# A change to a kernel

A Trainium2 kernel in Tile. Each change is traced through the code before it is run; then its result is given, and at the end why.

## The inputs

From the reference program:

~~~python
D_MODEL = 1024
BATCH = 1
SEQ = 1024
DEPTH = 2
N_EVEN = (DEPTH + 1) // 2
N_ODD = DEPTH // 2
RMS_EPS = 1e-6
A_WIDTH = D_MODEL
A_HEAD_DIM = 64
A_HEADS = A_WIDTH // A_HEAD_DIM
A_PATTERNS = ((128, 1), (512, 4), (2048, 16))
A_BLOCK = 128
B_WIDTH = D_MODEL
B_EXPAND = 128
B_HEADS = B_WIDTH // B_EXPAND
B_HEAD_DIM = B_WIDTH // B_HEADS
B_CHUNK = 64
EVEN_SIZES = (A_WIDTH, A_WIDTH, A_WIDTH, A_WIDTH, B_WIDTH, B_WIDTH, B_WIDTH, B_WIDTH)
EVEN_IN = sum(EVEN_SIZES)
EVEN_MIX = A_WIDTH + B_WIDTH
C_HEAD_K = 128
C_HEAD_V = 128
C_K_HEADS = D_MODEL // C_HEAD_K
C_V_HEADS = 2 * C_K_HEADS
C_KEY_WIDTH = C_K_HEADS * C_HEAD_K
C_VAL_WIDTH = C_V_HEADS * C_HEAD_V
C_CONV = 4
C_CHUNK = 64
C_CONV_CH = 2 * C_KEY_WIDTH + C_VAL_WIDTH
ODD_SIZES = (C_CONV_CH, C_VAL_WIDTH, C_V_HEADS, C_V_HEADS)
ODD_IN = sum(ODD_SIZES)
kernel_name = 'hybrid_dilated_hgrn2_gdn_trunk'
_drawn_inputs = setup_inputs
def setup_inputs(seed: int = 0) -> dict:
    key = jax.random.key(seed)
    ks = jax.random.split(key, 16)
    f32 = jnp.float32
    nrm = lambda k, shp, sc: jax.random.normal(k, shp, f32) * sc
    dt = jnp.exp(jax.random.uniform(ks[10], (N_ODD, C_V_HEADS), f32, math.log(1e-3), math.log(1e-1)))
    return {
        'x': nrm(ks[0], (BATCH, SEQ, D_MODEL), 1.0),
        'norm_w': 1.0 + nrm(ks[1], (DEPTH, D_MODEL), 0.02),
        'final_norm_w': 1.0 + nrm(ks[2], (D_MODEL,), 0.02),
        'even_w_in': nrm(ks[3], (N_EVEN, D_MODEL, EVEN_IN), D_MODEL ** -0.5),
        'even_w_out': nrm(ks[4], (N_EVEN, EVEN_MIX, D_MODEL), EVEN_MIX ** -0.5),
        'hgrn_lb_logits': nrm(ks[5], (N_EVEN, B_HEADS * B_EXPAND), 0.1),
        'hgrn_norm_w': 1.0 + nrm(ks[6], (N_EVEN, B_HEAD_DIM), 0.02),
        'odd_w_in': nrm(ks[7], (N_ODD, D_MODEL, ODD_IN), D_MODEL ** -0.5),
        'odd_conv_w': nrm(ks[8], (N_ODD, C_CONV, C_CONV_CH), C_CONV ** -0.5),
        'odd_dt_bias': jnp.log(jnp.expm1(dt)),
        'odd_a_log': jnp.log(jax.random.uniform(ks[9], (N_ODD, C_V_HEADS), f32, 1.0, 16.0)),
        'odd_norm_w': 1.0 + nrm(ks[11], (N_ODD, C_HEAD_V), 0.02),
        'odd_w_out': nrm(ks[12], (N_ODD, C_VAL_WIDTH, D_MODEL), C_VAL_WIDTH ** -0.5),
    }
def setup_inputs(seed=0):
    import zlib
    import numpy as np
    out = dict(_drawn_inputs(seed))
    spreads = {}
    factors = {'final_norm_w': 2.783, 'hgrn_norm_w': 5.788, 'odd_norm_w': 5.654}
    for name, (base, spread) in spreads.items():
        noise = np.random.default_rng([zlib.crc32(name.encode()), seed]).standard_normal(out[name].shape)
        drawn = base * np.exp(spread * noise) if base else spread * noise
        out[name] = jnp.asarray(drawn.astype(out[name].dtype))
    for name, factor in factors.items():
        out[name] = (out[name] * factor).astype(out[name].dtype)
    return out
~~~

## The kernel

This version passes the check below. Parts that the changes do not touch are left out, as marked.

~~~python
from contextlib import ExitStack
import numpy as np
import concourse.bass as bass
import concourse.tile as tile
from concourse import mybir
from concourse._compat import with_exitstack
F32 = mybir.dt.float32
F32R = mybir.dt.float32r
BF16 = mybir.dt.bfloat16
I32 = mybir.dt.int32
AF = mybir.ActivationFunctionType
ALU = mybir.AluOpType
PSUM = bass.MemoryType.PSUM
DRAM = bass.MemoryType.DRAM
P = 128
D = 1024
T = 1024
NT = T // P
KC = D // P
EPS = 1e-6
NW = 7
NFAR = 6
WG = 32 * NFAR + 256
C_ID = 0
C_G = C_ID + 128
C_TRI = C_G + WG
C_MS = C_TRI + 128
C_MA = C_MS + 128
C_LV = C_MA + 128
C_ID32 = C_LV + 5 * 16
C_T0 = C_ID32 + 32
C_ALL = C_T0 + 512
# ... lines 33 to 37 left out
    def count(dist):
        cnt = np.zeros(dist.shape, np.int64)
        for window, dil in ((128, 1), (512, 4), (2048, 16)):
            cnt += (dist >= 0) & (dist <= window) & (dist % dil == 0)
        return np.where(cnt > 0, 8.0 * np.log(np.maximum(cnt, 1)), -1e30)
    for n in range(NFAR):
        key = np.arange(32)[None, :] * 4 + a[:, None]
# ... lines 45 to 62 left out
def trunk_kernel(ctx: ExitStack, tc: tile.TileContext, x, ew, ewo, ow, owab, owo, nw, fnw, lbl, hnw,
# ... lines 64 to 66 left out
    cp = ctx.enter_context(tc.tile_pool(name="cp", bufs=1))
    wp = ctx.enter_context(tc.tile_pool(name="wp", bufs=3))
    hp = ctx.enter_context(tc.tile_pool(name="hp", bufs=1))
    dp = ctx.enter_context(tc.tile_pool(name="dp", bufs=1, space=DRAM))
    pp = ctx.enter_context(tc.tile_pool(name="pp", bufs=1, space=PSUM))
    BANKS = {"pj": 2, "a": 2, "b": 2, "c": 1, "d": 1}
    def bank(tag, shape, name):
        return pp.tile(shape, F32, name=name, tag=tag, bufs=BANKS[tag])
    ident = cp.tile([P, 128], F32, name="ident")
    epsc = cp.tile([P, 1], F32, name="epsc")
    dve.memset(epsc, EPS)
    def load_row(dst, row):
        nc.sync.dma_start(dst, bass.AP(tensor=row.tensor, offset=row.offset, ap=[[0, P], [1, row.shape[-1]]]))
# ... lines 80 to 84 left out
    def cut(src, hi, lo, name):
        raw = wp.tile([P, 512], F32, name=f"raw{name}", tag="raw", bufs=2)
        nc.sync.dma_start(raw, src)
        act.copy(hi, raw)
        dve.tensor_tensor(lo, raw, hi.bitcast(F32), op=ALU.subtract)
    def load_unit():
        i, (src, n) = next(queue, (0, (None, 0)))
        if src is owab:
            raw = wp.tile([P, KC * 32], F32, name="wab", tag="lo", bufs=NW)
# ... lines 94 to 96 left out
        for g in range(n):
            hi = wp.tile([P, 512], F32R, name=f"w{i}_hi{g}", tag="hi", bufs=NW)
            lo = wp.tile([P, 512], F32R, name=f"w{i}_lo{g}", tag="lo", bufs=NW)
# ... lines 100 to 102 left out
    ahead = []
    def unit(first=lambda: None):
        w = ahead.pop() if ahead else load_unit()
        first()
        ahead.append(load_unit())
        return w
    def by_k(w, n):
        m = 512 // n
        return [[z[:, k % m * n:k % m * n + n] for z in w[k // m]] for k in range(KC)]
    def mm3(ps, lh, ll, rh, rl, start, stop):
        pe.matmul(ps, lh, rh, start=start, stop=False)
        pe.matmul(ps, lh, rl, start=False, stop=False)
        pe.matmul(ps, ll, rh, start=False, stop=stop)
    def mix(main, fill, scale=1.0):
        debt = 0.0
        for need in main:
            debt += need * scale
            while debt > 0:
                did = next(fill, None)
                if did is None:
                    break
                debt -= did
    def blend(side, fill, scale=1.0):
        debt = 0.0
        for need, did in side:
            yield did
            debt += need * scale
            while debt > 0:
                did = next(fill, None)
                if did is None:
                    break
                debt -= did
                yield did
        yield from fill
    def drain(fill):
        for _ in fill:
            pass
    HN = {}
    def hn_tiles():
        for n in ("hi", "lo"):
            HN[n] = [hp.tile([P, 4, T], F32R, name=f"hn_{n}{i}", tag=f"{n}{i}") for i in range(2)]
    def hn(part, k, s):
        return HN[part][k // 4][:, k % 4, s]
    def rsqrt(y, x, tmp):
        dve.tensor_scalar(y.bitcast(I32), x.bitcast(I32), -0.5, 1597463007.0, op0=ALU.mult, op1=ALU.add)
        for _ in range(3):
            dve.scalar_tensor_tensor(tmp, x, -0.5, y, op0=ALU.mult, op1=ALU.mult)
            dve.tensor_tensor(tmp, tmp, y, op=ALU.mult)
            dve.scalar_tensor_tensor(y, tmp, 1.5, y, op0=ALU.add, op1=ALU.mult)
    def norm_stats(src, t, sm, scr, parts=1):
        ss = sm.tile([P, 2], F32, name=f"ss{t}", tag="ss", bufs=3)
# ... lines 154 to 159 left out
        sd = sm.tile([P, 1], F32, name=f"sd{t}", tag="sd", bufs=3)
        act.activation(sd, ss, AF.Sqrt, bias=epsc, scale=1.0 / D)
        rs = sm.tile([P, 1], F32, name=f"rs{t}", tag="rs", bufs=3)
        dve.reciprocal(rs, sd)
        return rs
    def norm_T(src, t, sm, nwb, xn):
        rs = norm_stats(src, t, sm, xn)
        dve.scalar_tensor_tensor(xn, src, rs, nwb, op0=ALU.mult, op1=ALU.mult)
        for h in range(2):
            ps = bank("a", [P, 4, 128], f"nt{t}_{h}")
            for c in range(4):
                pe.transpose(ps[:, c, :], xn[:, (4 * h + c) * 128:(4 * h + c + 1) * 128], ident)
            hi = HN["hi"][h][:, :, t * 128:(t + 1) * 128]
            act.copy(hi, ps)
            dve.tensor_tensor(HN["lo"][h][:, :, t * 128:(t + 1) * 128], ps, hi.bitcast(F32), op=ALU.subtract)
    def proj_cols(w, c, name, evac, halves=(0, 1), mid=None):
        w = by_k(w[2 * c:2 * c + 2], 128)
        for half in halves:
            ps = bank("pj", [P, 512], f"{name}_{half}")
            s = slice(half * 512, half * 512 + 512)
            for k, (hi, lo) in enumerate(w):
                mm3(ps, hi, lo, hn("hi", k, s), hn("lo", k, s), k == 0, k == KC - 1)
                if k == KC - 1:
                    if mid and half == 0:
                        mid()
                    evac(s, ps)
                if k % 2:
                    yield 1.3
    def proj_toks(w, name, evac, mid={}):
        w = by_k(w, 256)
        for t in range(NT):
            ps = bank("pj", [P, 256], f"{name}_{t}")
            s = slice(t * 128, t * 128 + 128)
            for k, (hi, lo) in enumerate(w):
                mm3(ps, hn("hi", k, s), hn("lo", k, s), hi, lo, k == 0, k == KC - 1)
                if k == KC - 1:
                    evac(t, ps)
                if k % 4 == 3:
                    yield 1.3
            if t in mid:
                mid[t]()
    def out_proj(groups, y_parts, hres, after, tags, lead=0.0):
        n_ = 0
        y = [y_parts(groups[0])]
        for g in groups:
            yh, yl = y.pop()
            w = unit(lambda: g < groups[-1] and y.append(y_parts(g + 1)))
            if lead and g == groups[0]:
                yield lead
            order = [(t, h) for t in range(NT) for h in range(2)]
            for t, half in order if g == 7 else sorted(order, key=lambda z: z[1]):
                s = slice(t * 128, t * 128 + 128)
                n = slice(half * 512, half * 512 + 512)
                ps = bank(tags[n_ % len(tags)], [P, 512], f"op{g}_{t}_{half}")
                n_ += 1
                for c in range(2):
                    mm3(ps, yh[c][:, s], yl[c][:, s], *w[2 * half + c], c == 0, c == 1)
                src, dst = hres(t, g)
                dve.tensor_tensor(dst[:, n], src[:, n], ps, op=ALU.add)
                if g == 7 and half:
                    after(t)
                yield 1.3
    def y_load(yh, yl, row):
        for c in range(2):
            for half in range(2):
                n = slice(half * 512, half * 512 + 512)
                cut(ymix[row + c * 128:row + c * 128 + 128, n], yh[c][:, n], yl[c][:, n], f"y{row}_{c}_{half}")
        return yh, yl
    def y_tile(tag, g):
        y = hp.tile([P, 2, 2, T], F32R, name=f"yp{tag}_{g}", tag=tag)
        return [y[:, 0, c, :] for c in range(2)], [y[:, 1, c, :] for c in range(2)]
    ymix = dp.tile([2 * D, T], F32, name="ymix")
    h1 = dp.tile([T, D], F32, name="h1")
    def even_layer(es):
        ep = es.enter_context(tc.tile_pool(name="ev", bufs=2))
        sm = es.enter_context(tc.tile_pool(name="evs", bufs=2))
        BIGS = {n: 2 for n in ("X0", "X1", "v", "sg", "y")}
        HGS = {"q": 2, "f": 2, "AT": 2, "tot": 2, "osb": 2, "kn": 1, "S": 1, "nwb": 1, "x": 2}
        WAY = {"nwb": 1, "yh": 2, "yl": 2, "xn": 2, "h4": 1, "h5": 1, "h6": 1, "h7": 1}
        pool_of = {}
        stage = ExitStack()
        def open_stage(name, tags=()):
            stage.close()
            p_ = stage.enter_context(tc.tile_pool(name=name, bufs=1))
            pool_of.clear()
            pool_of.update({t: (p_, n) for t, n in dict(tags).items()})
            pool_of.update({t: (ep, n) for t, n in BIGS.items()})
            return p_
        def big(tag, name, shape=(P, 1024), dt=F32):
            p_, n = pool_of[tag]
            return p_.tile(list(shape), dt, name=name, tag=tag, bufs=n)
        open_stage("hg", HGS)
        hn_tiles()
        xs = [big("osb", "x0")]
        warm = sm.tile([P, 2], F32, name="warm", bufs=1)
        act.activation(warm[:, 0:1], epsc, AF.Exp)
        nl = lbl.shape[0]
        lb, le, lm, ls, lb1 = (sm.tile([P, 8], F32, name=f"lb{i}", bufs=1) for i in range(5))
        lt = sm.tile([P, nl, 8], F32, name="lt", bufs=1)
# ... lines 259 to 285 left out
        masks = sm.tile([P, 5, 16], F32, name="lvm", bufs=1)
        nc.sync.dma_start(masks, cst[:, C_LV:C_LV + 80].rearrange("p (l c) -> p l c", l=5))
        id32 = sm.tile([P, 32], F32, name="id32", bufs=1)
        nc.sync.dma_start(id32, cst[:, C_ID32:C_ID32 + 32])
        hw = sm.tile([P, 1], F32, name="hw", bufs=1)
# ... lines 291 to 298 left out
            def ev_f(s, ps):
                act.activation(f[:, s], ps, AF.Sigmoid)
                act.activation(kt[:, s], ps, AF.Sigmoid, scale=-1.0)
# ... lines 302 to 311 left out
            def ev_v(t, ps):
                act.copy(v[:, t, :], ps[:, 0:128])
                act.activation(sg[:, t, :], ps[:, 128:256], AF.Sigmoid)
                dve.tensor_tensor(sg[:, t, :], ps[:, 128:256], sg[:, t, :], op=ALU.mult)
            yield from proj_toks(w, f"bi{b}", ev_v)
        INS = {}
        def hgrn_chain(b):
            q, qt, kt, f, v, sg = INS[b]
            AT = big("AT", f"AT{b}", (P, NT, 128))
            AD = sm.tile([P, NT, 32], F32, name=f"AD{b}", tag="ql")
# ... lines 322 to 386 left out
            S = big("S", f"bS{b}", (P, NT, 128))
# ... lines 388 to 399 left out
            ss = sm.tile([P, NT], F32, name=f"bss{b}", tag="bss")
            for h in range(2):
                ops = bank("b", [P, 4, 128], f"bops{b}_{h}")
                for c in range(4 * h, 4 * h + 4):
                    s = slice(c * 128, (c + 1) * 128)
                    pe.matmul(ops[:, c - 4 * h, :], AT[:, c, :], v[:, c, :], start=True, stop=c == 0)
                    if c:
                        pe.matmul(ops[:, c - 4 * h, :], qt[:, s], S[:, c - 1, :], start=False, stop=True)
                dve.tensor_copy(osb[:, 4 * h:4 * h + 4, :], ops)
                for c in range(4 * h, 4 * h + 4):
                    jk = sm.tile([P, 128], BF16, name=f"bj{b}_{c}", tag="bj")
                    act.activation(jk, ops[:, c - 4 * h, :], AF.Square, accum_out=ss[:, c:c + 1])
                yield 1.0
            sd = sm.tile([P, NT], F32, name=f"bsd{b}", tag="bsd")
            act.activation(sd, ss, AF.Sqrt, bias=epsc, scale=1.0 / 128)
            rs = sm.tile([P, NT], F32, name=f"brs{b}", tag="brs")
            dve.reciprocal(rs, sd)
            pool.tensor_tensor(sg, sg, rs[:, :, None].to_broadcast([P, NT, 128]), op=ALU.mult)
            pool.tensor_tensor(osb, osb, sg, op=ALU.mult)
            yield 7.0
            y = big("y", f"by{b}")
            for h in range(2):
                tp = bank("d", [P, 512], f"bt{b}_{h}")
                for c in range(4):
                    pe.transpose(tp[:, c * 128:(c + 1) * 128], osb[:, 4 * h + c, :], ident)
                act.activation(y[:, h * 512:h * 512 + 512], tp, AF.Copy, scale=hw)
            nc.sync.dma_start(ymix[D + b * 128:D + (b + 1) * 128, :], y)
        def attn_in(p):
            w = unit()
            q, k = big("X0", f"aq{p}"), big("X1", f"ak{p}")
            yield from proj_cols(w, 0, f"aq{p}", lambda s, ps: act.copy(q[:, s], ps))
            yield from proj_cols(w, 1, f"ak{p}", lambda s, ps: dve.tensor_copy(k[:, s], ps))
            w = unit()
            v = big("v", f"v{p}", (P, NT, 128))
            sg = big("sg", f"sg{p}", (P, NT, 128))
            INS[p] = [q, k, v, sg]
            def ev_v(t, ps):
                dve.tensor_copy(v[:, t, :], ps[:, 0:128])
                th = sm.tile([P, 128], F32, name=f"th{p}_{t}", tag="th")
                act.activation(th, ps[:, 128:256], AF.Tanh, scale=0.5)
                dve.scalar_tensor_tensor(sg[:, t, :], th, 1.0, ps[:, 128:256], op0=ALU.add, op1=ALU.mult)
            yield from proj_toks(w, f"av{p}", ev_v)
        def blocks(p):
            v = INS[p][2]
            V4 = at.tile([P, 4, NT, 128], F32, name=f"V4_{p}", tag="V4")
            for a in range(4):
                for b in range(4):
                    nc.sync.dma_start(V4[32 * a:32 * a + 32, b], v[32 * b:32 * b + 32])
            VF = at.tile([P, NFAR, 128], F32, name=f"VF{p}", tag="VF")
            vr = v.rearrange("(c a) t d -> a c t d", a=4)
            for a in range(4):
                nc.sync.dma_start(VF[32 * a:32 * a + 32], vr[a, :, 0:NFAR, :])
            return V4, VF
        def scores(p, i, den):
            q, k = INS[p][:2]
            qv = q.rearrange("p (t c a) -> p t a c", c=32, a=4)
            kv = k.rearrange("p (t c a) -> p t a c", c=32, a=4)
            far = max(i - 1, 0)
            w0 = WG - (256 + 32 * far if i else 128)
            n0 = 32 * NFAR if i else 32 * NFAR + 128
            S = [bank("a", [P, 512], f"S{p}_{i}_{e}") for e in range(2)]
            for a in range(4):
                r = slice(32 * a, 32 * a + 32)
                for e in range(2):
                    d = slice(64 * e, 64 * e + 64)
                    pe.matmul(S[e][r, n0:WG], qv[d, i, a, :], k[d, max(i - 1, 0) * 128:(i + 1) * 128], start=True, stop=True)
            for a in range(4):
                r = slice(32 * a, 32 * a + 32)
                for e in range(2 if far else 0):
                    d = slice(64 * e, 64 * e + 64)
                    pe.matmul(S[e][r, w0:n0], qv[d, i, a, :], kv[d, 0:far, a, :], start=True, stop=True)
            Pm = at.tile([P, 2, WG], F32, name=f"P{p}_{i}", tag="Pm", bufs=2)
            mx = sm.tile([P, 2], F32, name=f"mx{p}_{i}", tag="mx", bufs=3)
            for e in range(2):
                dve.tensor_tensor_reduce(Pm[:, e, w0:], S[e][:, w0:WG], G[:, w0:], 1.0, -3e38, op0=ALU.add, op1=ALU.max,
                                         accum_out=mx[:, e:e + 1])
            nmx = sm.tile([P, 2], F32, name=f"nm{p}_{i}", tag="nmx", bufs=3)
            dve.tensor_scalar(nmx, mx, -0.125, None, op0=ALU.mult)
            for e in range(2):
                act.activation(Pm[:, e, w0:], Pm[:, e, w0:], AF.Exp, bias=nmx[:, e:e + 1], scale=0.125,
                               accum_out=den[:, i, e:e + 1])
            return Pm, w0
        def turn(i, Pm, w0):
            dve.transpose(PB[:, :, i * WG + w0:(i + 1) * WG], Pm[:, :, w0:])
        def near(vb, o, j):
            n = 2 if j < NT - 1 else 1
            for b in range(4):
                s = j * WG + 32 * (NFAR + 4 + b)
                for a in range(4):
                    r = slice(32 * a, 32 * a + 32)
                    for e in range(2):
                        d = slice(64 * e, 64 * e + 64)
                        x = PB[r, e, s:s + 32]
                        if n == 2:
                            x = PB[r, e, s:s + 2 * (WG - 128)].rearrange("p (n x) -> p n x", n=2)[:, :, 0:32]
                        pe.matmul(o[a][d, 32 * j:32 * j + 32 * n], vb[0][r, b, j, d], x, start=j == 0 and b == 0,
                                  stop=False, skip_group_check=True)
        def distant(vb, o):
            for j in range(NFAR):
                s, n = (j + 2) * WG + 32 * (NFAR - 1), NFAR - j
                for a in range(4):
                    r = slice(32 * a, 32 * a + 32)
                    for e in range(2):
                        d = slice(64 * e, 64 * e + 64)
                        x = PB[r, e, s:s + n * (WG - 32)].rearrange("p (n x) -> p n x", n=n)[:, :, 0:32]
                        pe.matmul(o[a][d, 32 * (j + 2):256], vb[1][r, j, d], x, start=False, stop=j == NFAR - 1,
                                  skip_group_check=True)
        def weigh(p):
            sg, den = INS[p][3], DEN[p]
            rd = sm.tile([P, NT, 2], F32, name=f"rd{p}", tag="rd")
            rv = rd.rearrange("(c a) t e -> a c t e", a=4)
            for a in range(4):
                nc.sync.dma_start(rv[a], den[32 * a:32 * a + 32])
            dve.reciprocal(rd, rd)
            g = sg.rearrange("p t (e d) -> p t e d", e=2)
            pool.tensor_tensor(g, g, rd[:, :, :, None].to_broadcast([P, NT, 2, 64]), op=ALU.mult)
        def write(p):
            sg, o = INS[p][3], O[p]
            y = big("y", f"ay{p}")
            for h in range(2):
                tp = bank("a", [P, 512], f"gt{p}_{h}")
                for t in range(4):
                    pe.transpose(tp[:, t * 128:(t + 1) * 128], sg[:, 4 * h + t, :], ident)
                act.mul(y[:, h * 512:h * 512 + 512], tp, 0.5)
            yv = y.rearrange("p (t c a) -> p a t c", c=32, a=4)
            for a in range(4):
                dve.tensor_tensor(yv[:, a], o[a].rearrange("p (t c) -> p t c", c=32), yv[:, a], op=ALU.mult)
            nc.sync.dma_start(ymix[p * 128:(p + 1) * 128, :], y)
        def attn(p):
            DEN[p] = den = sm.tile([P, NT, 2], F32, name=f"den{p}", tag="den")
            for i in range(NT):
                if i == 2:
                    O[p] = [bank(t, [P, 256], f"o{p}_{n}") for n, t in enumerate("bbcd")]
                Pm, w0 = scores(p, i, den[:])
                if i > 1:
                    near(VB[p], O[p], i - 2)
                if i == 0 and p:
                    weigh(p - 1)
                yield 2.6
                if i == 0 and p:
                    rest(p - 1)
                if i == 1 and p:
                    write(p - 1)
                turn(i, Pm, w0)
                if i == 0:
                    VB[p] = blocks(p)
                yield 2.6
        def rest(p):
            near(VB[p], O[p], NT - 2)
            near(VB[p], O[p], NT - 1)
            distant(VB[p], O[p])
        DEN, O, VB = {}, {}, {}
        h, h2, ready = [], [], [0]
        def out_first(groups, tags, lead=0.0):
            if not h:
                lo = hp.tile([P, 4, D], F32, name="hres", tag="lo1")
                h.extend([big(n, f"hres{t}") for t, n in enumerate(("X0", "X1", "v", "sg"))] + [lo[:, t, :] for t in range(4)])
            yield from out_proj(groups, y_parts, hres, after, tags, lead)
        def hres(t, g):
            if g == 0:
                for n in range(ready[0], min(t + 3, NT)):
                    nc.sync.dma_start(h[n], x[n * 128:(n + 1) * 128, :])
                ready[0] = max(ready[0], min(t + 3, NT))
            if g >= 4 and not h2:
                h2.extend(h[:4] + [big(f"h{t}", f"hresb{t}") for t in range(4, 8)])
            return (h2 if g > 4 else h)[t], (h2 if g >= 4 else h)[t]
        def y_parts(g):
            if g < 7:
                r = y_load(*y_tile(("hi0", "hi1", "lo0")[g % 3], g), (g * 256 + D) % (2 * D))
                return r
            yh = [big("yh", f"yh{c}", dt=F32R) for c in range(2)]
            yl = [big("yl", f"yl{c}", dt=F32R) for c in range(2)]
            return y_load(yh, yl, D - 256)
        def after(t):
            if t == 0:
                hn_tiles()
                nwb1.append(big("nwb", "nwb1"))
                load_row(nwb1[0], nw[1])
            nc.sync.dma_start(h1[t * 128:(t + 1) * 128, :], h2[t])
            norm_T(h2[t], t, sm, nwb1[0], big("xn", f"xn1_{t}"))
        nwb1 = []
        drain(hgrn_in(0))
        for b in range(8):
            fill = hgrn_in(b + 1) if b < 7 else attn_in(0)
            mix(hgrn_chain(b), fill, 1.2)
            drain(fill)
        at = open_stage("at")
        G = at.tile([P, WG], F32, name="G")
        nc.sync.dma_start(G, cst[:, C_G:C_G + WG])
        PB = at.tile([P, 2, NT * WG + 192], F32, name="PB")
        with tc.manual_schedule(engines={mybir.EngineType.PE}):
            for p in range(8):
                fill = attn_in(p + 1) if p < 7 else out_first(range(4), ["pj"], 6.0)
                mix(attn(p), fill, 1.0)
                if p < 7:
                    drain(fill)
            weigh(7)
            rest(7)
            mix(iter([5.2]), fill)
            write(7)
            drain(fill)
        open_stage("wy", WAY)
        drain(out_first(range(4, 8), ["pj", "b"]))
# ... lines 603 to 605 left out
    gcd = dp.tile([P, 128], F32, name="gcd")
    def odd_layer(es):
        sp = es.enter_context(tc.tile_pool(name="od", bufs=1))
        gt = {n: sp.tile([P, NT, 16], F32, name=f"g_{n}") for n in ("beta", "gc", "ngc", "eg", "nbeg", "etl", "egl")}
        MS = sp.tile([P, 128], F32, name="MS")
        nc.sync.dma_start(MS, cst[:, C_MS:C_MS + 128])
        MA = sp.tile([P, 128], F32, name="MA")
        nc.sync.dma_start(MA, cst[:, C_MA:C_MA + 128])
        cws = sp.tile([P, 32, 4], F32, name="cws")
        nc.sync.dma_start(cws, cw)
        ow_ = sp.tile([P, 1], F32, name="onws")
        nc.sync.dma_start(ow_, onw)
        dve.tensor_scalar(ow_, ow_, 0.5, None, op0=ALU.mult)
        def gates():
            cs = sp.tile([P, 4, 128], F32, name="gcs_", tag="T64")
# ... lines 621 to 629 left out
            ab = sp.tile([P, T], F32, name="ab", tag="LpQ")
# ... lines 631 to 646 left out
            tmp = sp.tile([P, 6, NT, 16], F32, name="gtmp", tag="L", bufs=2)
# ... lines 648 to 676 left out
        KT, KN, SC, Q, BV, CQ, SS, VT, US = {}, {}, {}, {}, {}, {}, {}, {}, {}
        def conv(w, c, tile_no, name, dst, mid=None):
            ub = sp.tile([P, T + 3], F32, name=f"u{name}", tag="ub")
            dve.memset(ub[:, 0:3], 0.0)
            a = []
            def ev(s, ps):
                act.copy(ub[:, 3 + s.start:3 + s.stop], ps)
                if not a:
                    a.append(dst())
                act.activation(a[0][:, s], ub[:, 3 + s.start:3 + s.stop], AF.Copy, scale=cws[:, tile_no, 3:4])
                for i in range(3):
                    dve.scalar_tensor_tensor(a[0][:, s], ub[:, i + s.start:i + s.stop], cws[:, tile_no, i:i + 1], a[0][:, s],
                                             op0=ALU.mult, op1=ALU.add)
                act.activation(ub[:, s], a[0][:, s], AF.Tanh, scale=0.5)
                dve.scalar_tensor_tensor(a[0][:, s], ub[:, s], 1.0, a[0][:, s], op0=ALU.add, op1=ALU.mult)
            yield from proj_cols(w, c, f"p{name}", ev, mid=mid)
        def turn_qk(src, ss, name):
            tps = []
            for h in range(2):
                tp = bank("a", [P, 4, 128], f"{name}_{h}")
                for c in range(4):
                    pe.transpose(tp[:, c, :], src[:, (4 * h + c) * 128:(4 * h + c + 1) * 128], ident)
                for c in range(4):
                    jk = sp.tile([P, 128], BF16, name=f"j{name}_{h}_{c}", tag="jkq", bufs=2)
                    act.activation(jk, tp[:, c, :], AF.Square, accum_out=ss[:, 4 * h + c:4 * h + c + 1])
                tps.append(tp)
            return tps
        def k_tile(j):
            KT[j] = sp.tile([P, T], F32, name=f"kT{j}", tag="kT", bufs=3)
            return KT[j]
        def q_tile(j):
            Q[j] = sp.tile([P, T], F32, name=f"q{j}", tag="q", bufs=2)
            return Q[j]
        def turn_q(j):
            CQ[j] = sp.tile([P, NT], F32, name=f"cq{j}", tag="cq", bufs=3)
            ss = sp.tile([P, NT], F32, name=f"qss{j}", tag="qss", bufs=2)
            turn_qk(Q[j], ss, f"tq{j}")
            dve.tensor_scalar(CQ[j], ss, 4.0 * EPS, 128.0 * EPS, op0=ALU.add, op1=ALU.mult)
        def turn_k(j):
            ss = sp.tile([P, NT], F32, name=f"kss{j}", tag="kss", bufs=2)
            tps = turn_qk(KT[j], ss, f"tk{j}")
            rn = sp.tile([P, NT], F32, name=f"rn{j}", tag="rn", bufs=2)
            tm = sp.tile([P, NT], F32, name=f"rt{j}", tag="rt", bufs=2)
# ... lines 720 to 722 left out
            sc = SC[j] = sp.tile([P, 3, NT, 2], F32, name=f"sc{j}", tag="sc", bufs=3)
# ... lines 724 to 726 left out
            kn = KN[j] = sp.tile([P, NT, 128], F32, name=f"kn{j}", tag="kn", bufs=3)
            for h in range(2):
                (dve.tensor_copy if h else act.copy)(kn[:, 4 * h:4 * h + 4, :], tps[h])
        def v_tile(j, e):
            VT[e] = sp.tile([P, T], F32, name=f"vT{j}_{e}", tag="cv")
            return VT[e]
        def turn_v(j, e):
            if e == 0:
                BV[j] = sp.tile([P, NT, 2, 128], F32, name=f"bv{j}", tag="bv", bufs=2)
            for h in range(2):
                tp = bank("a", [P, 4, 128], f"tv{j}_{e}_{h}")
                for c in range(4):
                    pe.transpose(tp[:, c, :], VT[e][:, (4 * h + c) * 128:(4 * h + c + 1) * 128], ident)
                b_ = SC[j][:, 2, 4 * h:4 * h + 4, e:e + 1]
                dve.tensor_tensor(BV[j][:, 4 * h:4 * h + 4, e, :], tp, b_.to_broadcast([P, 4, 128]), op=ALU.mult)
        def proj(j):
            w = unit()
            yield from conv(w, 0, j, f"q{j}", lambda: q_tile(j), lambda: None if j else turn_k(0))
            if j < 7:
                yield from conv(w, 1, 9 + j, f"k{j + 1}", lambda: k_tile(j + 1), lambda: turn_q(j))
            w = unit()
            yield from conv(w, 0, 16 + 2 * j, f"v{j}_0", lambda: v_tile(j, 0), lambda: turn_k(j + 1) if j < 7 else turn_q(j))
            yield from conv(w, 1, 17 + 2 * j, f"v{j}_1", lambda: v_tile(j, 1), lambda: turn_v(j, 0))
            if j:
                yield from gate(j - 1, {1: lambda: turn_v(j, 1)})
            else:
                turn_v(0, 1)
        DONE, Z = [0] * 8, [{} for _ in range(8)]
        def gated(hh, t):
            if t in Z[hh] and t < DONE[hh]:
                pool.tensor_tensor(BV[hh][:, t], BV[hh][:, t], Z[hh].pop(t), op=ALU.mult)
        def gate(hh, mid):
            z7 = sp.tile([P, NT, 2, 128], F32, name="z7", tag="L", bufs=2) if hh == 7 else None
            def ev(t, ps):
                sz = z7[:, t] if hh == 7 else sp.tile([P, 2, 128], F32, name=f"sz{hh}_{t}", tag="sz", bufs=3)
                ps = ps.rearrange("p (e d) -> p e d", e=2)
                act.activation(sz, ps, AF.Tanh, scale=0.5)
                dve.scalar_tensor_tensor(sz, sz, 1.0, ps, op0=ALU.add, op1=ALU.mult)
                Z[hh][t] = sz
                gated(hh, t)
# ... lines 767 to 770 left out
        def way_out(hh):
            bv, ss, cq = BV[hh], SS[hh], CQ[hh]
            dve.scalar_tensor_tensor(ss, ss, 1.0 / 128, cq[:, :, None].to_broadcast([P, NT, 2]), op0=ALU.mult, op1=ALU.add)
            rs = sp.tile([P, NT, 2], F32, name=f"ors{hh}", tag="ors", bufs=2)
            tm = sp.tile([P, NT, 2], F32, name=f"ort{hh}", tag="ort")
# ... lines 776 to 780 left out
            for e in range(2):
                for h in range(2):
                    y = sp.tile([P, 512], F32, name=f"oy{hh}_{e}_{h}", tag="T64" if h else "oy")
# ... lines 784 to 789 left out
        def decays(hh, c, w):
            g = sp.tile([P, 2, 128], F32, name=f"gc{w}{hh}_{c}", tag=f"gc{w}", bufs=2)
            nc.sync.dma_start(g, bass.AP(tensor=gcd.tensor, offset=gcd.offset + (c * 16 + 2 * hh) * 128,
                                         ap=[[0, P], [128, 2], [1, 128]]))
            return g
        def invert(hh):
            kT = KT[hh]
            L = sp.tile([P, 16, 128], F32, name=f"L{hh}", tag="L", bufs=2)
            Lg = sp.tile([P, 16, 32], F32, name=f"Lg{hh}", tag="Lg")
            def decay_l(c):
                gcB = decays(hh, c, "l")
                dve.tensor_tensor(gcB, gcB, MS[:, None, :].to_broadcast([P, 2, 128]), op=ALU.add)
                for e in range(2):
                    act.activation(gcB[:, e, :], gcB[:, e, :], AF.Exp, scale=-1.0,
                                   bias=gt["gc"][:, c, 2 * hh + e:2 * hh + e + 1])
                return gcB
# ... lines 806 to 822 left out
            Lp = sp.tile([P, 32, 32], F32, name=f"Lp{hh}", tag="LpQ")
            dve.transpose(Lp, Lg.rearrange("p u j -> p j u")[:, :, None, :].to_broadcast([P, 32, 2, 16]))
            Tp = sp.tile([P, 32, 16], F32, name=f"Tp{hh}", tag="Tp")
            nc.sync.dma_start(Tp, cst[:, C_T0:C_T0 + 512].rearrange("p (i j) -> p i j", i=32))
            for k in range(31):
                n = k // 2 + 1
                tm = sp.tile([P, 31, 16], F32, name=f"tm{hh}_{k}", tag="tm")
# ... lines 830 to 832 left out
            Tn = sp.tile([P, 16, 32], F32, name=f"Tn{hh}", tag="tm")
            dve.transpose(Tn.rearrange("p u (j h) -> p j h u", h=2), Tp.rearrange("p i j -> p j i"))
            Un = sp.tile([P, 16, 32], F32, name=f"Un{hh}", tag="Lg")
            dve.transpose(Un, Tn)
            U = L
            T64 = sp.tile([64, 16, 64], F32, name=f"T64_{hh}", tag="T64")
# ... lines 839 to 846 left out
            Q_ = sp.tile([P, 16, 64], F32, name=f"Q{hh}", tag="LpQ")
# ... lines 848 to 889 left out
        def recur(hh):
            kT, kn, q, bv, U = KT[hh], KN[hh], Q[hh], BV[hh], US[hh]
            ss = SS[hh] = sp.tile([P, NT, 2], F32, name=f"oss{hh}", tag="oss", bufs=2)
            def decay_a(c):
                DA = decays(hh, c, "a")
                dve.tensor_tensor(DA, DA, MA[:, None, :].to_broadcast([P, 2, 128]), op=ALU.add)
                for e in range(2):
                    act.activation(DA[:, e, :], DA[:, e, :], AF.Exp, bias=gt["ngc"][:, c, 2 * hh + e:2 * hh + e + 1])
                return DA
            def attend(c):
                DA = ahead_a.pop()
                if c < NT - 1:
                    ahead_a.append(decay_a(c + 1))
                qk = bank("d", [P, 128], f"qk{hh}_{c}")
                s = slice(c * 128, (c + 1) * 128)
                pe.matmul(qk, kT[:, s], q[:, s], start=True, stop=True)
                A = sp.tile([P, 2, 128], F32, name=f"A{hh}_{c}", tag="A", bufs=2)
                dve.tensor_tensor(A, qk[:, None, :].to_broadcast([P, 2, 128]), DA, op=ALU.mult)
                return A
            ahead_a = [decay_a(0)]
            A = attend(0)
            St = None
            for c in range(NT):
                col = [slice(2 * hh + e, 2 * hh + e + 1) for e in range(2)]
                s = slice(c * 128, (c + 1) * 128)
                if c:
                    ks = bank("b", [P, 2, 128], f"ks{hh}_{c}")
                    pe.matmul(ks, kT[:, s], St, start=True, stop=True)
                    r_ = sp.tile([P, 2, 128], F32, name=f"r{hh}_{c}", tag="r")
# ... lines 919 to 923 left out
                    oq = sp.tile([P, 2, 128], F32, name=f"oq{hh}_{c}", tag="oq")
# ... lines 925 to 932 left out
                if c < NT - 1:
                    vt = sp.tile([P, 2, 128], F32, name=f"vt{hh}_{c}", tag="vt")
                    dve.tensor_tensor(vt, vp, gt["etl"][:, c, 2 * hh:2 * hh + 2, None].to_broadcast([P, 2, 128]), op=ALU.mult)
                vn = sp.tile([P, 2, 128], F32, name=f"vn{hh}_{c}", tag="vn")
                act.copy(vn, vp)
                yield 1.0
                if c < NT - 1:
                    kv = bank("b", [P, 2, 128], f"kv{hh}_{c}")
                    pe.matmul(kv, kn[:, c, :], vt, start=True, stop=True)
                    Sn = sp.tile([P, 2, 128], F32, name=f"S{hh}_{c}", tag="S", bufs=2)
# ... lines 943 to 952 left out
                A = attend(c + 1) if c < NT - 1 else None
# ... lines 954 to 957 left out
                for e in range(2):
                    jk = sp.tile([P, 128], BF16, name=f"oj{hh}_{c}_{e}", tag="jk", bufs=2)
# ... lines 960 to 964 left out
        def hres(t, g=None):
            r = hr[t // 4][:, t % 4, :]
            return (r, r) if g is not None else r
        def y_parts(g):
            if g:
                return y_load(*y_tile(f"lo{g % 2}", 8 + g), g * 256)
            yh = [sp.tile([P, T], F32R, name=f"oyh{c}", tag="kT", bufs=3) for c in range(2)]
            yl = [sp.tile([P, T], F32R, name=f"oyl{c}", tag="kn", bufs=3) for c in range(2)]
            y_load(yh, yl, 0)
            for t in range(NT):
                nc.sync.dma_start(hres(t), h1[t * 128:(t + 1) * 128, :])
            return yh, yl
        def after(t):
            o = sp.tile([P, D], F32, name=f"fo{t}", tag="kn", bufs=3)
            rs = norm_stats(hres(t), f"f{t}", sp, o, 2 if t == NT - 1 else 1)
            m = D // 2 if t == NT - 1 else D
            for n in range(0, D, m):
                dve.scalar_tensor_tensor(o[:, n:n + m], hres(t)[:, n:n + m], rs, nwf[:, n:n + m], op0=ALU.mult, op1=ALU.mult)
                nc.sync.dma_start(out[t * 128:(t + 1) * 128, n:n + m], o[:, n:n + m])
        def out_last(groups, tags):
            if not hr:
                hr.extend(hp.tile([P, 4, D], F32, name=f"hr{i}", tag=f"hi{i}") for i in range(2))
            yield from out_proj(groups, y_parts, hres, after, tags)
        def seq(*gs):
            for g in gs:
                yield from g
        def start():
            yield from conv(unit(), 1, 8, "k0", lambda: k_tile(0))
            yield from proj(0)
        fill = blend(gates(), start())
        while 0 not in KN:
            next(fill)
        drain(blend(invert(0), fill, 0.8))
        for hh in range(8):
            fill = proj(hh + 1) if hh < 7 else seq(gate(7, {}), out_last(range(3), ["pj"]))
            if hh < 7:
                fill = blend(invert(hh + 1), fill, 0.8)
            if hh:
                fill = blend(way_out(hh - 1), fill, 0.8)
            mix(recur(hh), fill, 2.8)
            drain(fill)
        nwf = sp.tile([P, D], F32, name="nwf", tag="ub")
        load_row(nwf, fnw)
# ... lines 1008 to 1010 left out
def host_layout(a):
    ew = a["even_w_in"][0]
    r128 = [np.arange(p * 128, p * 128 + 128) for p in range(8)]
    cols = []
    for s in r128:
        cols += [[s, 1024 + s], [np.r_[2048 + s, 3072 + s]]]
    for s in r128:
        cols += [[4096 + s, 5120 + s], [np.r_[6144 + s, 7168 + s]]]
    def unit(w, c):
        return np.concatenate([w[:, i].reshape(KC, P, len(i)).transpose(1, 0, 2).reshape(P, -1) for i in c], 1)
    def rows(w):
        return w.reshape(8, 2, P, 2, 512).transpose(0, 2, 3, 1, 4).reshape(8, P, 2 * D)
    ow = a["odd_w_in"][0]
    ocols = []
    for h, s in enumerate(r128):
        s2 = np.r_[h * 256:h * 256 + 256]
        ocols += [[s, 1024 + (s + 128) % 1024], [2048 + s2[:128], 2048 + s2[128:]], [4096 + s2]]
    ewo = a["even_w_out"][0]
    r = {
        "x": a["x"].reshape(T, D),
        "ew": np.stack([unit(ew, c) for c in cols]),
        "ewo": rows(np.concatenate([ewo[D:], ewo[:D]])),
        "ow": np.stack([unit(ow, c) for c in ocols]),
        "owab": unit(ow, [np.r_[6144:6176]]),
        "owo": rows(a["odd_w_out"][0]),
        "nw": a["norm_w"],
# ... lines 1037 to 1046 left out
_INS = ["x", "ew", "ewo", "ow", "owab", "owo", "nw", "fnw", "lbl", "hnw", "cw", "dtb", "alog", "onw", "cst"]
def kernel(**inputs):
# ... lines 1049 to 1053 left out
    for name in _INS:
        a = host[name]
        arrays[f"in_{name}_dram"] = a
        args.append(nc.dram_tensor(f"in_{name}_dram", a.shape, mybir.dt.from_np(a.dtype), kind="ExternalInput").ap())
    args.append(nc.dram_tensor("out_0_dram", (T, D), F32, kind="ExternalOutput").ap())
# ... lines 1059 to 1063 left out
~~~

## The check

Each version is built for the chip and then run in the instruction-level simulator with its race detector on. The run must end, and the outputs must be finite and agree with the reference within bounds. A version can fail by a data race, a semaphore race, a deadlock, NaN or inf, wrong values, a read of memory that it has not written, or a refusal by the build. The simulator fills memory that was never written with NaN and refuses most reads of bytes that still belong to an earlier tile. Tile gives a tile its slot at its first write; tiles of one tag take their slots in the order in which the code first writes them, while other ready work may be reordered; a deadlock over slots is found when the kernel is built. The race detector takes semaphore waits and drains, with what follows from them, as order. Queue order serves between TensorE's matmuls and transposes, except in the row-tile case below; on another engine it does not order a compute instruction's write after an earlier compute instruction's read, whatever the distance. It also counts as data races, when nothing orders them, two engines on one PSUM bank and 32-partition quadrant, reads included; two matmuls from different row tiles of one tiling mode into one bank and quadrant; and two Pool instructions in which different Q7 cores both read or both write the same 16 partitions, the cores being counted from each operand's start partition. A wait on an engine's compute instruction covers its earlier compute instructions. Most reads of SBUF or PSUM bytes last written under another tensor's name are refused, padding included.

## Change 1, to the kernel above

~~~diff
--- before.py
+++ after.py
@@ -207,7 +207,11 @@
             if lead and g == groups[0]:
                 yield lead
             order = [(t, h) for t in range(NT) for h in range(2)]
-            for t, half in order if g == 7 else sorted(order, key=lambda z: z[1]):
+            if lead and g == groups[0]:
+                order = order[8:] + order[:8]
+            elif g < 7:
+                order.sort(key=lambda z: z[1])
+            for t, half in order:
                 s = slice(t * 128, t * 128 + 128)
                 n = slice(half * 512, half * 512 + 512)
                 ps = bank(tags[n_ % len(tags)], [P, 512], f"op{g}_{t}_{half}")
@@ -426,32 +430,35 @@
             nc.sync.dma_start(ymix[D + b * 128:D + (b + 1) * 128, :], y)
         def attn_in(p):
             w = unit()
-            q, k = big("X0", f"aq{p}"), big("X1", f"ak{p}")
-            yield from proj_cols(w, 0, f"aq{p}", lambda s, ps: act.copy(q[:, s], ps))
-            yield from proj_cols(w, 1, f"ak{p}", lambda s, ps: dve.tensor_copy(k[:, s], ps))
-            w = unit()
             v = big("v", f"v{p}", (P, NT, 128))
             sg = big("sg", f"sg{p}", (P, NT, 128))
-            INS[p] = [q, k, v, sg]
+            INS[p] = [v, sg]
             def ev_v(t, ps):
                 dve.tensor_copy(v[:, t, :], ps[:, 0:128])
                 th = sm.tile([P, 128], F32, name=f"th{p}_{t}", tag="th")
                 act.activation(th, ps[:, 128:256], AF.Tanh, scale=0.5)
                 dve.scalar_tensor_tensor(sg[:, t, :], th, 1.0, ps[:, 128:256], op0=ALU.add, op1=ALU.mult)
             yield from proj_toks(w, f"av{p}", ev_v)
-        def blocks(p):
-            v = INS[p][2]
-            V4 = at.tile([P, 4, NT, 128], F32, name=f"V4_{p}", tag="V4")
-            for a in range(4):
-                for b in range(4):
-                    nc.sync.dma_start(V4[32 * a:32 * a + 32, b], v[32 * b:32 * b + 32])
-            VF = at.tile([P, NFAR, 128], F32, name=f"VF{p}", tag="VF")
-            vr = v.rearrange("(c a) t d -> a c t d", a=4)
-            for a in range(4):
-                nc.sync.dma_start(VF[32 * a:32 * a + 32], vr[a, :, 0:NFAR, :])
-            return V4, VF
+            w = unit()
+            q, k = big("X0", f"aq{p}"), big("X1", f"ak{p}")
+            INS[p] += [q, k]
+            yield from proj_cols(w, 0, f"aq{p}", lambda s, ps: act.copy(q[:, s], ps))
+            yield from proj_cols(w, 1, f"ak{p}", lambda s, ps: dve.tensor_copy(k[:, s], ps))
+        def blocks(p, h):
+            v = INS[p][0]
+            V4 = at.tile([P, 4, NT // 2, 128], F32, name=f"V4{h}_{p}", tag=f"V4{h}")
+            for b in range(4):
+                for a in range(4):
+                    nc.sync.dma_start(V4[32 * a:32 * a + 32, b], v[32 * b:32 * b + 32, NT // 2 * h:NT // 2 * h + NT // 2, :])
+            VB.setdefault(p, []).append(V4)
+            if h:
+                VF = at.tile([P, NFAR, 128], F32, name=f"VF{p}", tag="VF")
+                vr = v.rearrange("(c a) t d -> a c t d", a=4)
+                for a in range(4):
+                    nc.sync.dma_start(VF[32 * a:32 * a + 32], vr[a, :, 0:NFAR, :])
+                VB[p].append(VF)
         def scores(p, i, den):
-            q, k = INS[p][:2]
+            q, k = INS[p][2:]
             qv = q.rearrange("p (t c a) -> p t a c", c=32, a=4)
             kv = k.rearrange("p (t c a) -> p t a c", c=32, a=4)
             far = max(i - 1, 0)
@@ -492,20 +499,20 @@
                         x = PB[r, e, s:s + 32]
                         if n == 2:
                             x = PB[r, e, s:s + 2 * (WG - 128)].rearrange("p (n x) -> p n x", n=2)[:, :, 0:32]
-                        pe.matmul(o[a][d, 32 * j:32 * j + 32 * n], vb[0][r, b, j, d], x, start=j == 0 and b == 0,
+                        pe.matmul(o[a][d, 32 * j:32 * j + 32 * n], vb[j // 4][r, b, j % 4, d], x, start=j == 0 and b == 0,
                                   stop=False, skip_group_check=True)
-        def distant(vb, o):
-            for j in range(NFAR):
+        def distant(vb, o, js):
+            for j in js:
                 s, n = (j + 2) * WG + 32 * (NFAR - 1), NFAR - j
                 for a in range(4):
                     r = slice(32 * a, 32 * a + 32)
                     for e in range(2):
                         d = slice(64 * e, 64 * e + 64)
                         x = PB[r, e, s:s + n * (WG - 32)].rearrange("p (n x) -> p n x", n=n)[:, :, 0:32]
-                        pe.matmul(o[a][d, 32 * (j + 2):256], vb[1][r, j, d], x, start=False, stop=j == NFAR - 1,
+                        pe.matmul(o[a][d, 32 * (j + 2):256], vb[2][r, j, d], x, start=False, stop=j == NFAR - 1,
                                   skip_group_check=True)
         def weigh(p):
-            sg, den = INS[p][3], DEN[p]
+            sg, den = INS[p][1], DEN[p]
             rd = sm.tile([P, NT, 2], F32, name=f"rd{p}", tag="rd")
             rv = rd.rearrange("(c a) t e -> a c t e", a=4)
             for a in range(4):
@@ -514,7 +521,7 @@
             g = sg.rearrange("p t (e d) -> p t e d", e=2)
             pool.tensor_tensor(g, g, rd[:, :, :, None].to_broadcast([P, NT, 2, 64]), op=ALU.mult)
         def write(p):
-            sg, o = INS[p][3], O[p]
+            sg, o = INS[p][1], O[p]
             y = big("y", f"ay{p}")
             for h in range(2):
                 tp = bank("a", [P, 512], f"gt{p}_{h}")
@@ -527,45 +534,52 @@
             nc.sync.dma_start(ymix[p * 128:(p + 1) * 128, :], y)
         def attn(p):
             DEN[p] = den = sm.tile([P, NT, 2], F32, name=f"den{p}", tag="den")
+            if not p:
+                blocks(0, 0)
             for i in range(NT):
                 if i == 2:
                     O[p] = [bank(t, [P, 256], f"o{p}_{n}") for n, t in enumerate("bbcd")]
                 Pm, w0 = scores(p, i, den[:])
                 if i > 1:
                     near(VB[p], O[p], i - 2)
+                elif p:
+                    rest(p - 1, i)
                 if i == 0 and p:
                     weigh(p - 1)
+                if i == 1:
+                    blocks(p, 1)
                 yield 2.6
-                if i == 0 and p:
-                    rest(p - 1)
                 if i == 1 and p:
                     write(p - 1)
                 turn(i, Pm, w0)
-                if i == 0:
-                    VB[p] = blocks(p)
+                if i == 5 and p < 7:
+                    blocks(p + 1, 0)
                 yield 2.6
-        def rest(p):
-            near(VB[p], O[p], NT - 2)
-            near(VB[p], O[p], NT - 1)
-            distant(VB[p], O[p])
+        def rest(p, n):
+            near(VB[p], O[p], NT - 2 + n)
+            distant(VB[p], O[p], (range(2), range(2, NFAR))[n])
         DEN, O, VB = {}, {}, {}
-        h, h2, ready = [], [], [0]
+        h, h2, ready, asked = [], [], [4, 5, 6, 7, 0, 1, 2, 3], set()
         def out_first(groups, tags, lead=0.0):
             if not h:
                 lo = hp.tile([P, 4, D], F32, name="hres", tag="lo1")
                 h.extend([big(n, f"hres{t}") for t, n in enumerate(("X0", "X1", "v", "sg"))] + [lo[:, t, :] for t in range(4)])
             yield from out_proj(groups, y_parts, hres, after, tags, lead)
+        def load_h(n):
+            for t in [ready.pop(0) for _ in range(min(n, len(ready)))]:
+                nc.sync.dma_start(h[t], x[t * 128:(t + 1) * 128, :])
         def hres(t, g):
-            if g == 0:
-                for n in range(ready[0], min(t + 3, NT)):
-                    nc.sync.dma_start(h[n], x[n * 128:(n + 1) * 128, :])
-                ready[0] = max(ready[0], min(t + 3, NT))
+            if g == 0 and t not in asked:
+                asked.add(t)
+                load_h(1)
             if g >= 4 and not h2:
                 h2.extend(h[:4] + [big(f"h{t}", f"hresb{t}") for t in range(4, 8)])
             return (h2 if g > 4 else h)[t], (h2 if g >= 4 else h)[t]
         def y_parts(g):
             if g < 7:
                 r = y_load(*y_tile(("hi0", "hi1", "lo0")[g % 3], g), (g * 256 + D) % (2 * D))
+                if g == 0:
+                    load_h(2)
                 return r
             yh = [big("yh", f"yh{c}", dt=F32R) for c in range(2)]
             yl = [big("yl", f"yl{c}", dt=F32R) for c in range(2)]
@@ -594,8 +608,11 @@
                 if p < 7:
                     drain(fill)
             weigh(7)
-            rest(7)
-            mix(iter([5.2]), fill)
+            mix(iter([2.6]), fill)
+            rest(7, 0)
+            mix(iter([2.6]), fill)
+            rest(7, 1)
+            mix(iter([2.6]), fill)
             write(7)
             drain(fill)
         open_stage("wy", WAY)
@@ -1013,7 +1030,7 @@
     r128 = [np.arange(p * 128, p * 128 + 128) for p in range(8)]
     cols = []
     for s in r128:
-        cols += [[s, 1024 + s], [np.r_[2048 + s, 3072 + s]]]
+        cols += [[np.r_[2048 + s, 3072 + s]], [s, 1024 + s]]
     for s in r128:
         cols += [[4096 + s, 5120 + s], [np.r_[6144 + s, 7168 + s]]]
     def unit(w, c):
~~~

### Trace

1. Hunks in order.
 - `out_proj`: when `lead` is set and `g == groups[0]`, tokens 4..7 come before 0..3.
 - `attn_in`: V and gate columns are projected first (tags `v`, `sg`, `th`), then q and k (`X0`, `X1`). `INS[p]` becomes `[v, sg, q, k]`.
 - `blocks(p, h)`: V4 is split into tags `V40` and `V41`; VF is built with h = 1.
 - `scores`, `near`, `distant`, `weigh`, `write`: indices follow the new lists; `distant` takes `js`.
 - `attn`/`rest`: `rest` is cut in two, placed at i = 0 and i = 1, with `blocks` at i = 1 and i = 5.
 - `load_h`/`hres`: residual rows load in the order 4..7, 0..3.
 - Tail: `rest(7, 0)` and `rest(7, 1)` are interleaved with fill.
 - `host_layout`: the unit order of `ew` is swapped for the attention pairs.

2. Weights. `cols += [[np.r_[2048 + s, 3072 + s]], [s, 1024 + s]]` gives the 256-column V/gate unit first, and `attn_in` calls `unit()` for `proj_toks` first, then for `proj_cols`. The two swaps agree. The order in which `load_unit` takes units is set by `queue`, in lines left out, but its per-unit form is unchanged.

3. `out_proj` order. The list is (0,0),(0,1),…,(7,1); `order[8:]` starts at (4,0). For g = 0 the residual comes from `h[t]`. `y_parts(0)` calls `load_h(2)`, so h[4] and h[5] load; the request for t = 4 loads h[6], and so on. At each first use of t, two or more rows lie ahead, so h[0] is loaded at t = 6. All eight are written before being read. With `lead` 0 the `elif g < 7` branch sorts, and g = 7 keeps token order. Closed.

4. V4 halves. Does `blocks(p+1, 0)` at i = 5 read v rows already written? Each `yield 2.6` in `attn` buys two `yield 1.3` of `proj_toks`, which is one token tile. Before that call there are 11 yields, so all 8 token tiles are issued. It reads t = 0..3. Closed. Slot `V40` (bufs 1): `near(VB[p], O[p], 3)`, the last reader of `vb[0]`, is issued at i = 5, ahead of the call. Closed.

5. `V41` and VF at i = 1. Last readers for p-1: `near(6)` and `distant` 0, 1 in `rest(p-1, 0)` at i = 0; `near(7)` and `distant` 2..5 in `rest(p-1, 1)` at i = 1. `if i == 1: blocks(p, 1)` follows in the code. First use of `vb[1]` is j = 4 at i = 6. Index `vb[j // 4][r, b, j % 4, d]`: j = 0 gives (0,0), j = 7 gives (1,3). Closed.

6. PB. Does `turn(0)` of p overwrite anything that `rest(p-1, 1)` still needs? It writes columns 0..WG-1. `rest(p-1, 1)` reads from 4·WG upward (j = 2: `(j + 2) * WG`) and at 7·WG. `near(6)` begins at 6·WG. No overlap with block 0, and `turn(1)` is issued after `rest(p-1, 1)`, so Tile would order them in any case. Closed.

7. O banks: b, b, c, d. The group of p-1 ends with j = 5 in `rest(p-1, 1)`; `write(p-1)` reads them at i = 1, and the new O[p] is first written by `near(…, 0)` at i = 2. Only `start=j == 0 and b == 0` clears bits, so the later accumulations add; splitting `rest` changes no flag. Closed.

8. Slots of `sg`. `BIGS` gives `"sg": 2`. In `attn(p)` with p = 1, the live tiles are sg0 (read by `weigh(0)` and by the transposes in `write(0)`) and sg1 (read during `attn(2)`). The fill `attn_in(2)` makes sg2, which needs sg0's slot. Where is sg2 first written in code order, compared with `write(0)`? Run `mix(attn(1), attn_in(2), 1.0)`:
 - i = 0: `scores`, `rest(0, 0)`, `weigh(0)`, `yield 2.6`. Debt 2.6: two fill steps emit token tile 0 of `proj_toks`, whose `ev_v` at k = 7 writes `sg[:, 0, :]` of sg2. Debt 0.
 - `turn(0)`, `yield 2.6`: token tile 1.
 - i = 1: `scores`, `rest(0, 1)`, `blocks(1, 1)`, `yield 2.6`: token tile 2.
 - Only then `write(0)`, with `pe.transpose(tp…, sg[:, 4 * h + t, :], ident)`.
 So sg2's first write stands before the last readers of sg0. Before the change, q and k took 16 steps of 1.3, eight yields of `attn`, so sg2 began at about i = 4, past `write(0)`.

9. Does that order alone stop anything? The `dve.scalar_tensor_tensor(sg[:, t, :], th, 1.0, ps[:, 128:256], …)` of token tile 0 may wait for the transposes while other DVE work overtakes it. But it also reads `ps`, so the `pj` bank of tile 0 is not released until it runs. `BANKS` gives `"pj": 2`: tile 0 takes one bank, tile 1 the other, and tile 2 needs one of the two; tile 1's bank is held in the same way, since its own `scalar_tensor_tensor` also reads `ps` and writes sg2. The matmuls of tile 2 are issued before `write(0)`.

10. Can the transposes pass tile 2's matmuls? The loop stands under `with tc.manual_schedule(engines={mybir.EngineType.PE})`, which by its name and argument holds TensorE to code order. The Trainium skill's TensorE page says that only LDWEIGHTS is pulled ahead and that matmuls stay in program order; a transpose is a matmul there. The cycle is then:
 - tile 2's matmul waits for a `pj` bank, and tiles 0 and 1 hold both;
 - each of these banks waits for its tile's write of sg2 on VectorE;
 - that write waits for sg0's slot;
 - sg0's release waits for the transposes of `write(0)`;
 - those transposes stand behind tile 2's matmul on TensorE.
 Nothing breaks it: `write(0)` cannot come from elsewhere, and sg1 cannot give up its slot because `write(1)` lies further on.

11. Could `v` suffer the same? v2 takes v0's slot; v0's last readers are the DMAs of `blocks(0, 1)` in `attn(0)`. Free. q2 and k2 now start after 16 steps; q0 and k0 were last read in `attn(0)`. Free.

12. The residual tiles at p = 7: h[3] uses tag `sg` and needs sg6, released by `write(6)`. Its load is last of eight, after the lead of 6.0 and several 1.3 steps, so past `write(6)` at i = 1. Closed.

13. Weighing. Indices, PB, V4 and O accumulation hold. The one fault met is the cycle of steps 8 to 10, at p = 1, certain if TensorE keeps code order there. The remaining doubt is how strictly `manual_schedule` fixes that order. The forecast is a deadlock over the `sg` slots, found at the build.

Verdict before the run: it deadlocks (chance of passing: 10 in 100).

### Result

The version deadlocked.

~~~text
DeadlockException: Deadlock detected!
Tile hres_13321 (needed by I-13343, InstDMACopy from kernel.py::570) is waiting for a slot of tag 'lo1' of pool 'hp' (bufs=1); all of that tag's slots are held by hn_lo1_86.
Tile w21_hi3_7573 (needed by I-7577, InstTensorCopy from kernel.py::88) is waiting for a slot of tag 'hi' of pool 'wp' (bufs=7); all of that tag's slots are held by w20_hi0_7156, w20_hi1_7162, w20_hi2_7168, w20_hi3_7174, w21_hi0_7555, w21_hi1_7561, w21_hi2_7567.
Tile raww22_1_8125 (needed by I-8126, InstDMACopy from kernel.py::87) is waiting for a slot of tag 'raw' of pool 'wp' (bufs=2); all of that tag's slots are held by raww21_3_7575, raww22_0_8119.
Tile sg2_7580 (needed by I-7609, InstTensorScalarPtr from kernel.py::440) is waiting for a slot of tag 'sg' of pool 'ev' (bufs=2); all of that tag's slots are held by sg0_5955, sg1_6701.
Tile av2_2_7744 (needed by I-7745, InstMatmult from kernel.py::113) is waiting for a slot of tag 'pj' of pool 'pp' (bufs=2); all of that tag's slots are held by av2_0_7581, av2_1_7611.
If the tiles on a line above must be live at the same time, raise bufs= for their tag or give some of them another tag.
  line 1076, in kernel: with tile.TileContext(nc) as tc:
~~~

## Trying a fix

Steps 8 to 10 found this fault: `sg2_7580` waits while `sg0_5955` and `sg1_6701` hold the `sg` slots, and `av2_2_7744` waits while `av2_0_7581` and `av2_1_7611` hold `pj`. `write(p - 1)` must precede the yield that issues token tile 2.

~~~diff
--- before.py
+++ after.py
@@ -549,7 +549,7 @@
                 if i == 1:
                     blocks(p, 1)
+                    if p:
+                        write(p - 1)
                 yield 2.6
-                if i == 1 and p:
-                    write(p - 1)
                 turn(i, Pm, w0)
                 if i == 5 and p < 7:
~~~

Only token tiles 0 and 1 now precede the transposes of `write(p - 1)`, and they fit the two `pj` banks. The transposes need `weigh(p - 1)` and an `a` bank that the score reduction on VectorE frees, neither of which waits for the new `sg` tile. No space is added, and `rest(p - 1, 1)` still comes first. The remaining risk is that the reduction must overtake the blocked `sg` write, or that a fault hidden by this one shows. Chance of passing: 86 in 100.

The patched version passed the check.

The run confirms that moving `write(p - 1)` ahead of the yield cures the deadlock; the patched version was not run on a chip. It gives up having token tile 2 issued between `rest(p - 1, 1)` and the transposes. The cause's "must precede the yield" is too strong: for this cure only the two transposing passes over `sg` need to, and by the code they could stand alone after `weigh(p - 1)`, with the `o` multiplies left where they were; that narrower move was not run.

## Why change 1 failed

A tile's first write waits for the last reader of the tile whose slot it takes, so that reader must not stand, on an engine held to code order, behind work which that write has yet to release. The rule comes from the slot counts and the code order. The message names both slot waits, on `sg` and on `pj`; that the transposes stand behind token tile 2 on TensorE is read from the code. In the earlier passing kernel, 16 steps of `proj_cols` kept `sg2` back to i = 4, past `write(0)`.

On a chip. The build stops while the instructions are being ordered, so no program exists and nothing reaches a chip.

The trace in hindsight. The trace's forecast was right, and steps 8 to 10 decided it.

Step 3 is false in "At each first use of t, two or more rows lie ahead": at t = 2 only row 3 lies ahead and at t = 3 none, though every row is still loaded before its read. Step 6 overstates in "It writes columns 0..WG-1": at i = 0, `w0` is `WG - 128`, so `turn(0)` writes only the last 128 of them, and its conclusion stands.

Step 10 took it from the name and argument of `manual_schedule` that it holds TensorE to code order, and step 13 kept that as a doubt. The deadlock bears that reading out, and so does the patched version, which passes with the transposes moved ahead of token tile 2.

To carry over. When the order of work changes, find where a new tile's first write falls against the last reader of the tile whose slot it takes. Where that reader runs on an engine held to code order, check whether any work ahead of it there waits for this write, as token tile 2 did here through a PSUM bank.
